# A change to a kernel

A Trainium2 kernel in raw Bass. Each change is traced through the code before it is run; then its result is given, and at the end why.

## The inputs

From the reference program:

~~~python
D_MODEL = 2048
BATCH = 1
SEQ = 256
DEPTH = 1
CHUNK = 64
N_META = 16
LEAD_PAD = CHUNK - N_META
Q_BLOCK = 128
MIX_WIDTH = D_MODEL
RET_WIDTH = MIX_WIDTH // 2
MLA_WIDTH = MIX_WIDTH - RET_WIDTH
RET_HEADS = 8
RET_HEAD_DIM = RET_WIDTH // RET_HEADS
MLA_HEADS = 8
MLA_V_DIM = MLA_WIDTH // MLA_HEADS
MLA_NOPE_DIM = 128
MLA_ROPE_DIM = 64
Q_LORA = 512
KV_LORA = 256
MLA_QK_DIM = MLA_NOPE_DIM + MLA_ROPE_DIM
D_FF = 4 * D_MODEL
ROPE_BASE = 10000.0
EPS = 1e-6
IN_SIZES = [RET_WIDTH, RET_WIDTH, RET_WIDTH, RET_WIDTH, Q_LORA, KV_LORA, MLA_ROPE_DIM]
IN_WIDTH = int(sum(IN_SIZES))
IN_SPLITS = [int(v) for v in np.cumsum(IN_SIZES)[:-1]]
kernel_name = "hymba_retention_mla_streaming_block"
_drawn_inputs = setup_inputs
def setup_inputs(seed: int = 0) -> dict:
    key = jax.random.key(seed)
    ks = jax.random.split(key, 16)
    f32 = jnp.float32
    def w(k, shape, fan_in):
        return jax.random.normal(k, shape, f32) * (fan_in ** -0.5)
    def gain(k, shape):
        return 1.0 + 0.02 * jax.random.normal(k, shape, f32)
    return {
        "x": jax.random.normal(ks[0], (BATCH, SEQ, D_MODEL), f32),
        "meta_tokens": jax.random.normal(ks[1], (N_META, D_MODEL), f32),
        "norm_mix_g": gain(ks[2], (DEPTH, D_MODEL)),
        "w_in": w(ks[3], (DEPTH, D_MODEL, IN_WIDTH), D_MODEL),
        "ret_out_g": gain(ks[4], (DEPTH, RET_WIDTH)),
        "q_norm_g": gain(ks[5], (DEPTH, Q_LORA)),
        "w_uq": w(ks[6], (DEPTH, Q_LORA, MLA_HEADS * MLA_QK_DIM), Q_LORA),
        "kv_norm_g": gain(ks[7], (DEPTH, KV_LORA)),
        "w_uk": w(ks[8], (DEPTH, KV_LORA, MLA_HEADS * MLA_NOPE_DIM), KV_LORA),
        "w_uv": w(ks[9], (DEPTH, KV_LORA, MLA_HEADS * MLA_V_DIM), KV_LORA),
        "mla_out_g": gain(ks[10], (DEPTH, MLA_WIDTH)),
        "w_o": w(ks[11], (DEPTH, MIX_WIDTH, D_MODEL), MIX_WIDTH),
        "norm_mlp_g": gain(ks[12], (DEPTH, D_MODEL)),
        "w_up": w(ks[13], (DEPTH, D_MODEL, D_FF), D_MODEL),
        "w_down": w(ks[14], (DEPTH, D_FF, D_MODEL), D_FF),
        "final_norm_g": gain(ks[15], (D_MODEL,)),
    }
def setup_inputs(seed=0):
    import zlib
    import numpy as np
    out = dict(_drawn_inputs(seed))
    spreads = {}
    factors = {'ret_out_g': 8.0,
     'q_norm_g': 4.841,
     'kv_norm_g': 3.386,
     'mla_out_g': 4.997,
     'norm_mlp_g': 3.66,
     'final_norm_g': 2.751}
    for name, (base, spread) in spreads.items():
        noise = np.random.default_rng([zlib.crc32(name.encode()), seed]).standard_normal(out[name].shape)
        drawn = base * np.exp(spread * noise) if base else spread * noise
        out[name] = __import__('jax').numpy.asarray(drawn.astype(out[name].dtype))
    for name, factor in factors.items():
        out[name] = (out[name] * factor).astype(out[name].dtype)
    return out
~~~

## The kernel

This version passes the check below. Parts that the changes do not touch are left out, as marked.

~~~python
from contextlib import ExitStack
import numpy as np
import concourse.bass as bass
from concourse import mybir
F32 = mybir.dt.float32
F32R = mybir.dt.float32r
ALU = mybir.AluOpType
ACT = mybir.ActivationFunctionType
AX = mybir.AxisListType
P = 128
D = 2048
FRAMES = 256
META = 16
TOK = META + FRAMES
CHUNK = 64
HEADS = 8
HD = 128
NOPE, ROPE = 128, 64
QL, KVL = 512, 256
DFF = 8192
EPS = 1e-6
KT = D // P
W = KT * P
RAWS = 4
PLAN = [("kv", 0), ("kv", 1), *(("cq", k) for k in range(QL // P)), ("kr", 0), ("V", 0)]
for h in range(HEADS):
    PLAN += [("M", h // 2)] * (h % 2 == 0) + [("gate", h - 1)] * (h > 0) + [("q", h), ("k", h), ("v", h)]
PLAN += [("gate", HEADS - 1)]
CHUNK_OF = {name: c for c, name in enumerate(PLAN)}
BLOCK_OF = {name: b for b, name in enumerate(n for n in PLAN if n[0] not in "VM")}
# ... lines 31 to 38 stand in the diff
GROUP = 512
GROUPS = D // GROUP
PER_CHUNK = W // GROUP
HALF_D = SEG // 2
C_SEG = SEG + 2 * HALF_D
# ... lines 44 to 54 left out
PAIR_CHUNKS = [C_MLP + s * C_SEG + SEG + d for s in range(SEGS) for d, (kind, _) in enumerate(down_mix(s)) if kind == "pair"]
PAIR_OF = {c: i for i, c in enumerate(PAIR_CHUNKS)}
# ... lines 57 to 62 stand in the diff
M_R, M_K = 2 * QL, 3 * QL
K_ID, K_CEN, K_ONE, K_DIST, K_MASK, K_LG, K_COSR, K_SINR, K_COSM, K_SINM, K_EPS, K_SEL, K_TAIL = (
    0, 128, 256, 384, 896, 1312, 1320, 1592, 1864, 2136, 2432, 2433, 2435)
K_END = 2437
G_MIX, G_Q, G_KV, G_RET, G_MLA, G_MLP, G_FIN = 0, 16, 20, 22, 30, 38, 54
G_END = 70
# ... lines 69 to 76 left out
mla_s_ps mla_s mla_max mla_exp mla_inv mla_p pt_ps pt_m pt_f mla_o_ps mla_o mla_sq mla_ss mla_ss_ps mla_sd
mla_rstd mla_a mla_hi mla_lo
# ... lines 79 to 85 stand in the diff
w_0a w_0b w_0c w_1a w_1c part_hi part_lo""".split()
def hymba_block(nc, w_in, w_o, w_up, w_down, x_all, x_frames, gains_in, consts_in, gfin_in, out):
    ctx = ExitStack()
    with ctx:
        sem = {n: ctx.enter_context(nc.semaphore(n)) for n in EVENTS}
# ... lines 91 to 95 left out
        def place(name, shape, dt=F32):
            t = nc.alloc_sbuf_tensor_at(name, [P] + shape, dt, offset=here[0])
            size = 4
            for n in shape:
                size *= n
            here[0] += (size + 31) // 32 * 32
            return t
        raw = [place(f"raw{i}", [W]) for i in range(RAWS)]
        hi = [place(f"hi{i}", [W], F32R) for i in range(2)]
        lo = [place(f"lo{i}", [W], F32R) for i in range(2)]
        xs_at = here[0]
        xs = place("xs", [KT, 2 * TOK], F32R)
        hid_at = here[0]
        hid = place("hid", [2 * HEADS, 2 * TOK], F32R)
# ... lines 110 to 118 left out
        gate = place("gate", [FRAMES])
# ... lines 120 to 123 left out
        res = place("res", [TILES, D])
        half_at = here[0]
        half_b = [place(f"half_b{i}", [FRAMES]) for i in range(2)]
        gains = place("gains", [G_END])
# ... lines 128 to 130 left out
        rstdx = place("rstdx", [TOK])
        sum_sq = place("sum_sq", [FRAMES])
# ... lines 133 to 138 stand in the diff
        ones_r = place("ones_r", [P], F32R)
        mu = place("mu", [3])
        assert here[0] <= nc.sbuf_usable_end
        here[0] = hid_at + 2 * KT * TOK * 4
        mla_o = place("mla_o", [HEADS, FRAMES])
# ... lines 144 to 149 left out
        probs = place("probs", [SCORES])
        assert here[0] <= rest_at
# ... lines 152 to 158 stand in the diff
        x_sq = place("x_sq", [KT, TOK])
        here[0] = hid_at + HEADS * 2 * TOK * 4
# ... lines 161 to 174 left out
        pt_m = place("pt_m", [P])
# ... lines 176 to 190 left out
        gfin = place("gfin", [D])
# ... lines 192 to 212 left out
        fin_sq = place("fin_sq", [GROUP])
        here[0] = rstdx_at
        fin_ss = place("fin_ss", [TILES, GROUPS])
        fin_pre = place("fin_pre", [TILES])
# ... lines 217 to 222 left out
        def bank(name):
# ... lines 224 to 230 stand in the diff
        center = consts[:, K_CEN:K_CEN + P]
        ones = consts[:, K_ONE:K_ONE + P]
# ... lines 233 to 238 left out
        eps = consts[:, K_EPS:K_EPS + 1]
# ... lines 240 to 245 left out
        def gain(col):
            return gains[:, bass.ds(col, 1)]
# ... lines 248 to 262 left out
        def _(sp):
            def load(src, c, more=0):
                if c >= RAWS:
                    before = c - (RAWS_MLP if c >= C_MLP + RAWS_MLP else RAWS)
                    sp.wait_ge(sem["lo_ready"], 2 * before + 2 + 2 * more)
                    if before in PAIR_OF:
                        sp.wait_ge(sem["t_4"], PAIR_OF[before] + 1)
                sp.dma_start(raw[raw_of(c)][:], src).then_inc(raw_landed[raw_of(c)], 16)
# ... lines 271 to 288 left out
            sp.dma_start(consts[:], consts_in).then_inc(sem["consts_landed"], 16)
            load(w_in[6], 6)
            load(w_in[7], 7)
# ... lines 292 to 305 stand in the diff
                    load(w_up[SEG * s + j], c0 + j)
                for d in range(2 * HALF_D):
                    load(w_down[2 * HALF_D * s + d], c0 + SEG + d)
                    if s == SEGS - 1 and d == HALF_D:
                        sp.wait_ge(sem["chunk_used"], 2 * (c0 + SEG))
                        sp.dma_start(gfin[:], gfin_in).then_inc(sem["gfin"], 16)
# ... lines 312 to 315 left out
            sp.dma_start(out[:, 1, 0:ACT_SCALED], res[:, 1, 0:ACT_SCALED]).then_inc(sem["stored"], 16)
            sp.wait_ge(sem["fin_dve"], 4)
            sp.dma_start(out[:, 1, ACT_SCALED:], res[:, 1, ACT_SCALED:]).then_inc(sem["stored"], 16)
            sp.wait_ge(sem["stored"], 48)
        @block.tensor
# ... lines 321 to 327 stand in the diff
                    if n % 8 == 0:
                        pe.wait_ge(sem["lo_ready"], 2 * c + n // 8 + 1 + 2 * more)
                    if n == 0 and first and b >= 2:
                        pe.wait_ge(sem["acc_read"], b - 1 + bmore)
                    if ready is not None:
                        ready(k)
                    wh = hi[c % 2][:, k * P:k * P + P]
                    wl = lo[c % 2][:, k * P:k * P + P]
                    end = last and n == KT - 1
                    if end:
                        mm(a[:, FRAMES:], wl, hi_of(k), False, False)
# ... lines 339 to 346 stand in the diff
                return xs[:, k, META:TOK]
            def inside(steps):
                return lambda k: steps[k]() if k in steps else None
# ... lines 350 to 356 left out
            def narrow(name, ready=None):
                c, b = CHUNK_OF[name], BLOCK_OF[name]
                for k in range(KT):
                    if k % 8 == 0:
                        pe.wait_ge(sem["lo_ready"], 2 * c + k // 8 + 1)
                    if k == 0:
                        pe.wait_ge(sem["acc_read"], b - 1)
                    if ready is not None:
                        ready(k)
                    m = narrow_step(c, k, b)
                    if k % 8 == 7:
                        m.then_inc(sem["chunk_used"], 1)
# ... lines 369 to 376 left out
                        m.then_inc(sem["chunk_used"], 1)
                for c in range(2):
                    pe.wait_ge(sem["lo_ready"], 2 * c + 2)
# ... lines 380 to 384 left out
                            m.then_inc(sem["chunk_used"], 1)
                    m.then_inc(sem["chunk_used"], 1)
# ... lines 387 to 395 left out
                pe.wait_ge(sem["lo_ready"], 2 * c + 1)
# ... lines 397 to 403 left out
                m.then_inc(sem["chunk_used"], 1)
                pe.wait_ge(sem["lo_ready"], 2 * c + 2)
# ... lines 406 to 419 left out
                pe.wait_ge(sem["lo_ready"], 2 * c + 2)
# ... lines 421 to 444 left out
                                m.then_inc(sem["chunk_used"], 1)
# ... lines 446 to 453 left out
                pe.wait_ge(sem["mla_o"], h)
# ... lines 455 to 474 left out
                pe.wait_ge(sem["pt_m"], 2 * h + 2)
# ... lines 476 to 480 left out
                   True).then_inc(sem["mla_o_ps"], 1)
# ... lines 482 to 485 left out
                pe.wait_ge(sem["acc_read"], BLOCK_OF["v", g] + 1)
                pe.wait_ge(sem["qn_lo"], p + 1)
                if g:
                    pe.wait_ge(sem["ret_sd"], g)
# ... lines 490 to 504 left out
                   True).then_inc(sem["ret_o_ps"], 1)
            def ret_var(g):
                pe.wait_ge(sem["ones_r"], 1)
                pe.wait_ge(sem["ret_sq_hi"], g + 1)
                pe.wait_ge(sem["ret_sq_lo"], g + 1)
                mm(ps_y[:, 0:FRAMES], ones_r[:], sq_lo[:], True, False)
                mm(ps_y[:, 0:FRAMES], ones_r[:], sq_hi[:], False, True).then_inc(sem["var_ps"], 1)
# ... lines 512 to 528 left out
                mm(ps_kn[:, 0:FRAMES], ones, sum_sq[:]).then_inc(sem["mla_ss_ps"], 1)
            for h in range(HEADS):
# ... lines 531 to 546 left out
                if early:
                    mla_values(h)
                else:
# ... lines 550 to 589 stand in the diff
                elif s == SEGS - 1 and n % 2 == 0:
# ... lines 591 to 593 left out
                else:
                    assert t == 0
# ... lines 596 to 607 stand in the diff
                def mixed_act(n):
# ... lines 609 to 611 left out
                pe.wait_ge(sem["lo_ready"], 2 * c + 1)
# ... lines 613 to 620 left out
                pe.wait_ge(sem["lo_ready"], 2 * c + 2)
# ... lines 622 to 625 left out
                    pe.wait_ge(sem["acc_read"], B_MLP + SEG * (s + 1))
# ... lines 627 to 629 left out
            def quad_chunk(s, c, q, banks, firsts, lasts):
                for j in range(PER_CHUNK):
                    if j % 2 == 0:
                        pe.wait_ge(sem["lo_ready"], 2 * c + j // 2 + 1)
# ... lines 634 to 636 left out
                    if j % 2 == 1:
                        m.then_inc(sem["chunk_used"], 1)
            for s in range(SEGS):
                c0, b0 = C_MLP + s * C_SEG, B_MLP + s * SEG
                def m_parts(k):
                    pe.wait_ge(sem["m_lo"], k + 1)
# ... lines 643 to 656 stand in the diff
                    kind, n = mixes[d]
# ... lines 658 to 678 left out
                            pe.wait_ge(sem["lo_ready"], 2 * c + j // 2 + 1)
# ... lines 680 to 683 left out
        def _(act):
            def copy(o, i):
                return act.activation(o, i, ACT.Copy)
            def split_hi(c, part, more=0):
                if c >= C_END:
                    return
                if part == 0:
                    act.wait_ge(raw_landed[raw_of(c)], 16 * landings(c) + 4 * more)
                act.wait_ge(sem["chunk_used"], 2 * (c - 2) + part + 1 + 2 * more)
                if c in PAIR_OF and part == 1:
                    act.wait_ge(sem["t_2"], PAIR_OF[c] + 1)
                copy(halves(hi, c, part), raw_half(c, part)).then_inc(sem["hi_ready"], 1)
                if c in PAIR_OF and part == 1:
                    act.wait_ge(sem["t_4"], PAIR_OF[c] + 1)
                    act.wait_ge(sem["t_used"], PAIR_OF[c])
                    copy(t_hi[:], t_raw[:]).then_inc(sem["t_hi"], 1)
            def b_copy(c, w, more=0):
                act.wait_ge(sem["chunk_used"], 2 * c + 2 + 2 * more)
                return copy(half_b[w % 2][:], acc_of[0][:, FRAMES:]).then_inc(sem["half_b"], 1)
            acc_of = [None]
            def wide_block(c, b, w, more=0, ahead=True):
                acc_of[0] = acc[b % 2]
                if ahead:
                    split_hi(c + 2, 0, more)
                b_copy(c, w, more)
                if ahead:
                    split_hi(c + 2, 1, more)
            act.dma_start(gains[:], gains_in).then_inc(sem["gains_landed"], 16)
            act.dma_start(x_in[:, 0:2, :], x_all[:, 0:2, :]).then_inc(x_part[0], 16)
            act.wait_ge(sem["meta_pad"], 1)
# ... lines 714 to 721 left out
                                   scale=gain(G_MIX + k)).then_inc(sem["x_hi"], 1)
# ... lines 723 to 746 left out
            act.wait_ge(sem["acc_read"], 2)
# ... lines 748 to 751 left out
                act.wait_ge(sem["acc_read"], BLOCK_OF["cq", k] + 1)
# ... lines 753 to 773 left out
                act.wait_ge(sem["chunk_used"], 2 * c + 2)
                copy(plain[:], a[:, 0:TOK])
                copy(swapped_[0:64, :], a[64:128, 0:TOK])
                copy(swapped_[64:128, :], a[0:64, 0:TOK]).then_inc(sem["acc_read"], 1)
# ... lines 778 to 804 left out
                act.wait_ge(sem["chunk_used"], 2 * c + 2)
# ... lines 806 to 812 left out
                act.wait_ge(sem["acc_read"], BLOCK_OF["q", h] + 1)
# ... lines 814 to 824 left out
            def mla_turned(h):
                act.wait_ge(sem["pt_ps"], h + 1)
                for n in range(2):
                    act.activation(pt_m[0:2 * META, n * CHUNK:(n + 1) * CHUNK], ps_v[0:2 * META, CHUNK:P], ACT.Identity,
                                   scale=consts[0:2 * META, K_TAIL + n:K_TAIL + n + 1]).then_inc(sem["pt_m"], 1)
            def mla_square(h):
                act.wait_ge(sem["mla_o"], h + 1)
                act.activation(t2[:], mla_o[:, h, :], ACT.Square).then_inc(sem["mla_sq"], 1)
            def ret_decay(g):
                if g:
                    act.wait_ge(sem["ret_s"], 2 * g)
# ... lines 836 to 841 stand in the diff
            def ret_root(g):
                act.wait_ge(sem["var_ps"], g + 1)
                act.activation(z[:], ps_y[:, 0:FRAMES], ACT.Sqrt, bias=eps, scale=1.0 / HD).then_inc(sem["ret_sd"], 1)
            def ret_round(g):
                act.wait_ge(sem["ret_a"], g + 1)
                copy(hid[:, g, META:TOK], cen[:]).then_inc(sem["ret_hi"], 1)
            def gate_exp(g):
                act.wait_ge(sem["gate_z"], g + 1)
                act.activation(gate[:], gate_z[:], ACT.Exp, scale=-1.0).then_inc(sem["gate_exp"], 1)
            for h in range(HEADS):
# ... lines 852 to 873 left out
                if early:
                    mla_square(h)
                    split_hi(CHUNK_OF["v", h] + 2, 0)
# ... lines 877 to 887 stand in the diff
            acc_of[0] = acc[BLOCK_OF[LAST] % 2]
            def mla_round(k):
# ... lines 890 to 922 stand in the diff
            def read_out(s, g, names):
                for name in names:
                    copy(kept_of(g, name), prod[name][:]).then_inc(sem["p_read"], 1)
            def square(g, t):
# ... lines 927 to 931 left out
                    act.wait_ge(sem["fin_ss"], TILES * g + t)
                act.activation(fin_sq[:], res[:, t, g * GROUP:(g + 1) * GROUP], ACT.Square,
                               accum_out=fin_ss[:, t, g:g + 1]).then_inc(sem["fin_ss"], 1)
            for s in range(SEGS):
                c0, b0, w0 = C_MLP + s * C_SEG, B_MLP + s * SEG, W_MLP + s * SEG
                for j in range(SEG):
                    n = SEG * s + j
                    pair = (j - PLAIN) // 2
                    acc_of[0] = acc[(b0 + j) % 2]
# ... lines 941 to 951 stand in the diff
                        act.activation(sq[:], r[:], ACT.Square).then_inc(sem["up_sq"], 1)
                        act.activation(act_p[:, slot, 0:FRAMES], r[:], ACT.Square).then_inc(sem["up_hi"], 1)
                    elif s == SEGS - 1:
                        if pair == 0:
                            act.wait_ge(sem["merged"], 2 * STEPS * s)
                        act.activation(t2[:], r[:], ACT.Square).then_inc(sem["up_sq"], 1)
                        act.activation(act_x[:, pair, 0:FRAMES], r[:], ACT.Square).then_inc(sem["up_hi"], 1)
# ... lines 959 to 966 stand in the diff
                    split_hi(c + 2, 0)
                    if d == 0:
                        sums_hi(PAIRS * s + PAIRS - 1)
                    if kind == "second" and n == QUADS - 1:
                        act.wait_ge(sem["chunk_used"], 2 * c + 2)
# ... lines 972 to 976 left out
                        act.wait_ge(sem["chunk_used"], 2 * c + 2)
# ... lines 978 to 992 left out
                act.wait_ge(sem["fin_ss"], TILES * (GROUPS - 1) + t + 1)
                act.wait_ge(sem["fin_pre"], 3)
# ... lines 995 to 1000 left out
        def _(dve):
            def tt(o, a, b, op):
                return dve.tensor_tensor(o, a, b, op)
            def split_lo(c, part, more=0):
                if c >= C_END:
                    return
                p = PAIR_OF.get(c)
                if p is not None:
                    u = raw[raw_of(c)][:].rearrange("p (j f) -> p j f", j=PER_CHUNK)
                    t_of = t_raw[:].rearrange("p (j f) -> p j f", j=3)
                if p is not None and part == 0:
                    dve.wait_ge(raw_landed[raw_of(c)], 16 * landings(c))
                    if p:
                        dve.wait_ge(sem["t_lo"], p)
                    tt(t_of[:, 0:2, :], u[:, 1:3, :], u[:, 2:4, :], ALU.subtract).then_inc(sem["t_31"], 1)
                    dve.wait_ge(sem["t_31"], p + 1)
                    tt(u[:, 2, :], u[:, 1, :], t_of[:, 1, :], ALU.subtract).then_inc(sem["t_2"], 1)
                if p is not None and part == 1:
                    dve.wait_ge(sem["t_2"], p + 1)
                    tt(t_of[:, 2, :], u[:, 0, :], u[:, 2, :], ALU.subtract).then_inc(sem["t_4"], 1)
                dve.wait_ge(sem["hi_ready"], 2 * c + part + 1 + 2 * more)
                tt(halves(lo, c, part), raw_half(c, part), halves(hi, c, part).bitcast(F32),
                   ALU.subtract).then_inc(sem["lo_ready"], 1)
                if p is not None and part == 1:
                    dve.wait_ge(sem["t_hi"], p + 1)
                    tt(t_lo[:], t_raw[:], t_hi[:].bitcast(F32), ALU.subtract).then_inc(sem["t_lo"], 1)
            def sum_ab(o, b, w, wmore=0):
                dve.wait_ge(sem["half_b"], w + 1 + wmore)
                return tt(o, acc[b % 2][:, 0:FRAMES], half_b[w % 2][:], ALU.add)
            def x_rest(k):
                dve.wait_ge(sem["x_hi"], k + 1)
# ... lines 1032 to 1045 left out
                dve.wait_ge(sem["chunk_used"], 2 * c + 2)
                dve.tensor_copy(ckv[:, c, :], acc[c % 2][:, 0:TOK]).then_inc(sem["acc_read"], 1)
# ... lines 1048 to 1124 left out
            dve.wait_ge(sem["acc_read"], BLOCK_OF["kr", 0] + 1)
# ... lines 1126 to 1153 left out
                    dve.wait_ge(sem["chunk_used"], 2 * CHUNK_OF["V", 0] + 2)
# ... lines 1155 to 1195 left out
                dve.wait_ge(sem["acc_read"], BLOCK_OF["k", h] + 1)
# ... lines 1197 to 1204 left out
                dve.wait_ge(sem["chunk_used"], 2 * c + 2)
                tt(rv[:], acc[b % 2][:, 0:TOK], rstdx[:], ALU.mult).then_inc(sem["acc_read"], 1)
# ... lines 1207 to 1233 left out
                dve.wait_ge(sem["mla_o_ps"], h + 1)
                dve.tensor_copy(mla_o[:, h, :], ps_qn[:, 0:FRAMES]).then_inc(sem["mla_o"], 1)
# ... lines 1236 to 1260 left out
            def ret_norm(g):
                dve.wait_ge(sem["gate_exp"], g + 1)
                dve.wait_ge(sem["ret_sd"], g + 1)
                dve.scalar_tensor_tensor(out=gate[:], in0=gate[:], scalar=1.0, in1=z[:], op0=ALU.add,
                                         op1=ALU.mult).then_inc(sem["gate_den"], 1)
                dve.wait_ge(sem["gate_den"], g + 1)
                dve.reciprocal(r[:], gate[:]).then_inc(sem["ret_inv"], 1)
                dve.wait_ge(sem["ret_inv"], g + 1)
                dve.wait_ge(sem["gate"], g + 1)
                dve.scalar_tensor_tensor(out=cen[:], in0=cen[:], scalar=gain(G_RET + g), in1=r[:], op0=ALU.mult,
                                         op1=ALU.mult).then_inc(sem["ret_a"], 1)
            def ret_rest(g):
                dve.wait_ge(sem["ret_hi"], g + 1)
                tt(hid[:, g, TOK + META:], cen[:], hid[:, g, META:TOK].bitcast(F32), ALU.subtract).then_inc(sem["ret_lo"], 1)
# ... lines 1275 to 1277 left out
                sum_ab(gate_z[:], BLOCK_OF["gate", g], HALF_OF["gate", g]).then_inc(sem["acc_read"], 1)
# ... lines 1279 to 1310 left out
            def mla_scale(k):
                tt(mla_o[:, k, :], mla_o[:, k, :], rstd[:], ALU.mult).then_inc(sem["mla_a"], 1)
            def mla_rest(k):
                dve.wait_ge(sem["mla_hi"], k + 1)
                dve.scalar_tensor_tensor(out=hid[:, HEADS + k, TOK + META:], in0=mla_o[:, k, :], scalar=gain(G_MLA + k),
                                         in1=hid[:, HEADS + k, META:TOK].bitcast(F32), op0=ALU.mult,
# ... lines 1317 to 1358 stand in the diff
                   act_w[:, n % PAIRS, 0, P:].bitcast(F32), ALU.subtract).then_inc(sem["s_lo"], 1)
            def mixed_acts(n):
                a0, a1, b0_, b1 = t2[:, 0:P], t2[:, P:], sq[:, 0:P], sq[:, P:]
                tt(sums[:, 0, :], a1, b1, ALU.add).then_inc(sem["s_sum"], 1)
                tt(sums[:, 2, :], a0, a1, ALU.subtract).then_inc(sem["s_sum"], 1)
# ... lines 1364 to 1399 left out
            def group_gain(g):
                dve.wait_ge(sem["gfin"], 16)
                dve.wait_ge(sem["fin_ss"], TILES * (g + 1))
                for t in range(TILES):
                    part = res[:, t, g * GROUP:(g + 1) * GROUP]
                    tt(part, part, gfin[:, g * GROUP:(g + 1) * GROUP], ALU.mult).then_inc(sem["fin_g"], 1)
            merges = 0
            for s in range(SEGS):
                c0, b0, w0 = C_MLP + s * C_SEG, B_MLP + s * SEG, W_MLP + s * SEG
                for j in range(SEG):
                    n = SEG * s + j
                    pair = (j - PLAIN) // 2
# ... lines 1412 to 1417 stand in the diff
                    if j > PLAIN and j % 2 == 0:
                        sums_lo(PAIRS * s + pair - 1)
                    dve.wait_ge(sem["acc_read"], b0 + j + 1)
# ... lines 1421 to 1435 left out
                    if s and j < PLAIN:
                        for _ in range((2, 2, 1, 2, 2, 1, 2, 2)[j]):
                            merge(merges)
# ... lines 1439 to 1445 stand in the diff
                    if d == 0:
                        sums_lo(PAIRS * s + PAIRS - 1)
                    split_lo(c + 2, 1)
                    if kind == "second" and n == QUADS - 1:
                        dve.wait_ge(sem["chunk_used"], 2 * c + 2)
# ... lines 1451 to 1458 left out
                            dve.wait_ge(sem["chunk_used"], 2 * c + 2)
# ... lines 1460 to 1465 left out
                dve.tensor_reduce(fin_pre[:, t:t + 1], fin_ss[:, t, 0:GROUPS - 1], AX.X, ALU.add).then_inc(sem["fin_pre"], 1)
            dve.wait_ge(sem["fin_pre"], 2)
            dve.tensor_scalar(fin_pre[:], fin_pre[:], 1.0 / D, EPS, ALU.mult, ALU.add).then_inc(sem["fin_pre"], 1)
# ... lines 1469 to 1482 left out
        def _(pool):
            def tt(o, a, b, op):
                return pool.tensor_tensor(o, a, b, op)
            pool.memset(sum_sq[:], 0.0).then_inc(sem["meta_pad"], 1)
            def q_cos(h):
                pool.wait_ge(sem["acc_read"], BLOCK_OF["q", h] + 1)
                tt(rq[:], zq[:], cos_r[:, META:], ALU.mult).then_inc(sem["rq_cos"], 1)
            def k_cos(h):
                pool.wait_ge(sem["acc_read"], BLOCK_OF["k", h] + 1)
# ... lines 1492 to 1504 left out
            for h in range(HEADS):
# ... lines 1506 to 1510 left out
                k_cos(h)
# ... lines 1512 to 1529 stand in the diff
    c[:, K_ID:K_ID + P] = np.eye(P)
    c[:, K_CEN:K_CEN + P] = np.eye(P) - 1.0 / P
# ... lines 1532 to 1563 left out
def blocks(w):
    k, n = w.shape
    return w.reshape(k // P, P, n // P, P).transpose(2, 1, 0, 3).reshape(n // P, P, k)
# ... lines 1567 to 1571 left out
def kernel(x, meta_tokens, norm_mix_g, w_in, ret_out_g, q_norm_g, w_uq, kv_norm_g, w_uk, w_uv, mla_out_g, w_o,
# ... lines 1573 to 1602 left out
    frames = rows(a(x)[0].T)
    tokens = np.concatenate([rows(a(meta_tokens).T), frames], 2)
# ... lines 1605 to 1613 stand in the diff
    aps = {n: nc.dram_tensor(n, v.shape, mybir.dt.from_np(v.dtype), kind="ExternalInput").ap() for n, v in ins.items()}
    aps["out"] = nc.dram_tensor("out", (P, TILES, D), F32, kind="ExternalOutput").ap()
# ... lines 1616 to 1618 left out
~~~

## The check

Each version is built for the chip and then run in the instruction-level simulator with its race detector on. The run must end, and the outputs must be finite and agree with the reference within bounds. A version can fail by a data race, a semaphore race, a deadlock, NaN or inf, wrong values, a read of memory that it has not written, or a refusal by the build. The simulator fills memory that was never written with NaN and refuses most reads of bytes that still belong to an earlier tile. The race detector takes semaphore waits and drains, with what follows from them, as order. Queue order serves between TensorE's matmuls and transposes, except in the row-tile case below; on another engine it does not order a compute instruction's write after an earlier compute instruction's read, whatever the distance. It also counts as data races, when nothing orders them, two engines on one PSUM bank and 32-partition quadrant, reads included; two matmuls from different row tiles of one tiling mode into one bank and quadrant; and two Pool instructions in which different Q7 cores both read or both write the same 16 partitions, the cores being counted from each operand's start partition. A wait on an engine's compute instruction covers its earlier compute instructions. Most reads of SBUF or PSUM bytes last written under another tensor's name are refused, padding included.

## Change 1, to the kernel above

~~~diff
--- before.py
+++ after.py
@@ -31,8 +31,8 @@
 HALF_OF = {name: w for w, name in enumerate(n for n in PLAN if n[0] in ("cq", "q", "gate"))}
 LAST = ("gate", HEADS - 1)
 C_GATE7 = CHUNK_OF[LAST]
-C_WO, B_WO, W_WO = len(PLAN), len(BLOCK_OF), len(HALF_OF)
-C_MLP, B_MLP, W_MLP = C_WO + KT, B_WO + KT, W_WO + KT
+C_WO = len(PLAN)
+C_MLP, B_MLP, W_MLP = C_WO + KT, len(BLOCK_OF), len(HALF_OF)
 SEGS = 4
 SEG = DFF // P // SEGS
 TILES = FRAMES // P
@@ -57,6 +57,8 @@
 READ_ORDER = ("p2", "p6", "p1", "p7", "p5", "p4", "p3")
 STEPS = 7
 WO_ORDER = [*range(HEADS - 1), *range(HEADS, 2 * HEADS), HEADS - 1]
+WO_ALL = KT // 2
+WO_PARTS = (KT - WO_ALL) // PER_CHUNK
 PIECES = ((0, 0, 2), (0, 2, 4), (1, 0, 4), (0, 4, 8), (1, 4, 8))
 X_PARTS = ((0, 2), (2, 4), (4, 8), (8, 12), (12, 16))
 ACT_SCALED = 1024
@@ -79,7 +81,7 @@
 rq_sw rq_cos rq_sin rq_ready rk_cos rk_sin rk_ready decay ret_s_ps ret_y_ps ret_s ret_v
 ret_o_ps cen ret_mu ones_r ret_sq ret_sq_hi ret_sq_lo var_ps ret_sd ret_inv ret_a ret_hi ret_lo
 gate_z gate_exp gate_den gate
-x_back wo_res ht_ps ht gfin m_hi m_lo h_sq h_ss h_ss_ps h_sd h_rstd
+x_back wo_ps h_sum ht_ps ht gfin m_hi m_lo h_sq h_ss h_ss_ps h_sd h_rstd
 up_r up_sq up_hi up_lo s_sum s_hi s_lo t_31 t_2 t_4 t_hi t_lo t_used p_read p8_read merged
 dn_ps dn_h fin_ss fin_g fin_pre fin_sd fin_rstd fin_act fin_dve stored
 gains_landed consts_landed table_in
@@ -133,6 +135,7 @@
         rstd = place("rstd", [FRAMES])
         sq_at = here[0]
         sq = place("sq", [FRAMES])
+        diag = sq
         z = place("z", [FRAMES])
         r = place("r", [FRAMES])
         t2 = place("t2", [FRAMES])
@@ -152,7 +155,6 @@
         here[0] = hid_at + (2 * KT * TOK + HEADS * FRAMES) * 4
         decay = place("decay", [D_END])
         ret_v = place("ret_v", [3 * P])
-        h_res = place("h_res", [KT, FRAMES])
         assert here[0] <= rest_at
         here[0] = hid_at
         x_in = place("x_in", [KT, TOK])
@@ -224,7 +226,7 @@
             return ctx.enter_context(nc.psum_tensor(name, [P, 512], F32))
         acc = [bank(f"acc{i}") for i in range(2)]
         ps_qn, ps_qr, ps_kn, ps_v, ps_x, ps_y = (bank(n) for n in ("ps_qn", "ps_qr", "ps_kn", "ps_v", "ps_x", "ps_y"))
-        turned = (ps_qn, ps_qr)
+        wo_acc = ((ps_qn, ps_kn), (ps_v, acc[(BLOCK_OF[LAST] + 1) % 2]), (ps_qr, acc[BLOCK_OF[LAST] % 2]), (ps_x, ps_y))
         prod = {"p1": ps_qr, "p2": ps_kn, "p3": ps_v, "p4": acc[1], "p5": ps_x, "p6": ps_qn, "p7": acc[0], "p8": ps_y}
         tail_acc = {2: (ps_kn, ps_qn), 3: (ps_qr, ps_x)}
         ident = consts[:, K_ID:K_ID + P]
@@ -292,14 +294,12 @@
             with sp.Fori(1, C_WO // 4 - 1) as i:
                 for j in range(4):
                     load(w_in[4 * i + 4 + j], 4 + j, 4 * i)
-            for j in range(4):
+            for j in range(KT):
                 load(w_o[j], C_WO + j)
-            sp.wait_ge(sem["mla_o_ps"], HEADS)
-            sp.wait_ge(sem["ret_o_ps"], HEADS)
-            sp.dma_start(h_res[:], x_frames).then_inc(sem["x_back"], 16)
-            with sp.Fori(1, KT // 4) as i:
-                for j in range(4):
-                    load(w_o[4 * i + j], C_WO + j, 4 * i)
+                if j == 3:
+                    for done in ("mla_o_ps", "ret_o_ps", "gate_exp", "gate"):
+                        sp.wait_ge(sem[done], HEADS)
+                    sp.dma_start(res[:], x_frames).then_inc(sem["x_back"], 16)
             for s in range(SEGS):
                 c0 = C_MLP + s * C_SEG
                 for j in range(SEG):
@@ -321,7 +321,7 @@
         def _(pe):
             def mm(o, l, m, start=True, stop=True):
                 return pe.matmul(o, l, m, start=start, stop=stop)
-            def wide(c, b, wide_of, hi_of, more=0, bmore=0, first=True, last=True, span=(0, KT), ready=None, late=False):
+            def wide(c, b, wide_of, hi_of, more=0, bmore=0, first=True, last=True, span=(0, KT), ready=None):
                 a = acc[b % 2]
                 for n in range(*span):
                     k = n
@@ -339,8 +339,8 @@
                     m = mm(a[:].rearrange("p (a t) -> p a t", a=2), wh, wide_of(k), first and n == 0, end)
                     if not end:
                         m = mm(a[:, FRAMES:], wl, hi_of(k), False, False)
-                    if n % 8 == 7 and not (late and n == 7):
-                        m.then_inc(sem["chunk_used"], 2 if late else 1)
+                    if n % 8 == 7:
+                        m.then_inc(sem["chunk_used"], 1)
             def x_wide(k):
                 return xs[:, k, :].rearrange("p (a t) -> p a t", a=2)[:, :, META:]
             def x_hi(k):
@@ -550,40 +550,70 @@
                     mla_turn(h)
                 if h:
                     ret_var(h - 1)
-                narrow(("v", h), ready=inside({10: mla_total}) if early else None)
+                narrow(("v", h), ready=inside({12: mla_total}) if early else None)
                 if not early:
                     mla_values(h)
             frames(LAST, ready=inside({
                 3: lambda: ret_scores(HEADS - 1), 13: lambda: ret_values(HEADS - 1)}))
-            def hid_wide(k):
-                return hid[:, k, :].rearrange("p (a t) -> p a t", a=2)[:, :, META:]
-            def hid_hi(k):
-                return hid[:, k, META:TOK]
-            def wo_block(j, **more):
-                wide(C_WO + j, B_WO + j, lambda k: hid_wide(WO_ORDER[k]), lambda k: hid_hi(WO_ORDER[k]), **more)
-            def mixed(k, j):
+            def product(o, x, w, first, last):
+                mm(o[:], x[0], w[0], first, False)
+                mm(o[:], x[0], w[1], False, False)
+                return mm(o[:], x[1], w[0], False, last)
+            def unit(c, j):
+                return hi[c % 2][:, j * GROUP:(j + 1) * GROUP], lo[c % 2][:, j * GROUP:(j + 1) * GROUP]
+            def wo_ready(k):
                 tile = WO_ORDER[k]
-                if tile == 3 and j == 1:
-                    ret_var(HEADS - 1)
                 if tile < HEADS:
                     pe.wait_ge(sem["ret_lo"], tile + 1)
                 else:
                     pe.wait_ge(sem["mla_lo"], tile - HEADS + 1)
-            for span in ((0, HEADS - 1), (HEADS - 1, KT - 1), (KT - 1, KT)):
-                for j in range(2):
-                    wo_block(j, span=span, ready=lambda k, j=j: mixed(k, j), late=j == 1)
-            def turn(j):
-                pe.wait_ge(sem["acc_read"], B_WO + j + 1)
-                if j % 4 == 0 and j:
-                    pe.wait_ge(sem["ht"], TILES * (j // 4))
-                for t in range(TILES):
-                    m = pe.transpose(turned[t][:, j % 4 * P:j % 4 * P + P], h_res[:, j, t * P:t * P + P], ident)
-                if j % 4 == 3:
+            def wo_act(k, t):
+                tile = WO_ORDER[k]
+                return (hid[:, tile, META + t * P:META + t * P + P], hid[:, tile, TOK + META + t * P:TOK + META + t * P + P])
+            def wo_turn(g):
+                pe.wait_ge(sem["ht"], TILES * (g + 1))
+                for j in range(PER_CHUNK):
+                    for t in range(TILES):
+                        m = pe.transpose(wo_acc[g][j // 2][:, j % 2 * FRAMES + t * P:j % 2 * FRAMES + t * P + P],
+                                         res[:, t, g * GROUP + j * P:g * GROUP + j * P + P], ident)
                     m.then_inc(sem["ht_ps"], 1)
-            turn(0)
-            for j in range(2, KT):
-                wo_block(j)
-                turn(j - 1)
+            pe.wait_ge(sem["mla_o"], HEADS)
+            pe.wait_ge(sem["mla_sd"], 1)
+            pe.wait_ge(sem["pt_m"], 2 * HEADS)
+            for k in range(WO_ALL):
+                c = C_WO + k
+                wo_ready(k)
+                for g in range(GROUPS):
+                    if g % 2 == 0:
+                        pe.wait_ge(sem["lo_ready"], 2 * c + g // 2 + 1)
+                    for t in range(TILES):
+                        if k == 0 and g == 1 and t == 0:
+                            ret_var(HEADS - 1)
+                            pe.wait_ge(sem["acc_read"], BLOCK_OF[LAST])
+                        if k == 0 and g == 2 and t == 0:
+                            pe.wait_ge(sem["acc_read"], BLOCK_OF[LAST] + 1)
+                        if k == 0 and g == 3 and t == 1:
+                            pe.wait_ge(sem["ret_sd"], HEADS)
+                        m = product(wo_acc[g][t], wo_act(k, t), unit(c, g), k == 0, False)
+                    if g % 2 == 1:
+                        m.then_inc(sem["chunk_used"], 1)
+            for g in range(GROUPS):
+                for n in range(WO_PARTS):
+                    c = C_WO + WO_ALL + WO_PARTS * g + n
+                    k0 = WO_ALL + PER_CHUNK * n
+                    pe.wait_ge(sem["lo_ready"], 2 * c + 2)
+                    for t in range(TILES):
+                        for j in range(PER_CHUNK):
+                            wo_ready(k0 + j)
+                            m = product(wo_acc[g][t], wo_act(k0 + j, t), unit(c, j), False,
+                                        n == WO_PARTS - 1 and j == PER_CHUNK - 1)
+                            if t == TILES - 1 and j == 1:
+                                m.then_inc(sem["chunk_used"], 1)
+                        if n == WO_PARTS - 1 and t == 0:
+                            m.then_inc(sem["wo_ps"], 1)
+                    m.then_inc(sem["chunk_used"], 1)
+                    if n == 0 and g:
+                        wo_turn(g - 1)
             def act_of(s, n, t):
                 if n < PLAIN:
                     tile = act_p[:, n, :]
@@ -596,12 +626,6 @@
                     i = (n - PLAIN) // 2
                     return act_w[:, i, 0, 0:P], act_w[:, i, 1, 0:P]
                 return tile[:, t * P:t * P + P], tile[:, FRAMES + t * P:FRAMES + t * P + P]
-            def product(o, x, w, first, last):
-                mm(o[:], x[0], w[0], first, False)
-                mm(o[:], x[0], w[1], False, False)
-                return mm(o[:], x[1], w[0], False, last)
-            def unit(c, j):
-                return hi[c % 2][:, j * GROUP:(j + 1) * GROUP], lo[c % 2][:, j * GROUP:(j + 1) * GROUP]
             def pair_chunk(s, g, i, c):
                 mix, first, last = 2 * s + g, i == 0, i == PAIRS - 1
                 p, a, b = PAIR_OF[c], PLAIN + 2 * i, PLAIN + 2 * i + 1
@@ -643,14 +667,17 @@
                 if s:
                     pe.wait_ge(sem["p_read"], STEPS * 2 * s - 1)
                 for j in range(SEG):
-                    wide(c0 + j, b0 + j, x_wide, x_hi, ready=m_parts if s == 0 and j == 0 else None)
                     if s == 0 and j == 0:
-                        turn(KT - 1)
-                        pe.wait_ge(sem["h_ss"], KT)
-                        mm(ps_x[:, 0:FRAMES], ones, sum_sq[:]).then_inc(sem["h_ss_ps"], 1)
+                        pe.wait_ge(sem["m_lo"], KT - PER_CHUNK)
+                        wide(c0, b0, x_wide, x_hi, last=False, span=(0, 6))
+                        wo_turn(GROUPS - 1)
+                        wide(c0, b0, x_wide, x_hi, first=False, span=(6, KT), ready=m_parts)
+                        pe.wait_ge(sem["h_ss"], TILES)
+                        mm(ps_qn[:, 0:FRAMES], ones, diag[:]).then_inc(sem["h_ss_ps"], 1)
+                    else:
+                        wide(c0 + j, b0 + j, x_wide, x_hi)
                 cd = c0 + SEG
                 if s == 0:
-                    pe.wait_ge(sem["ht"], TILES * KT // 4)
                     pe.wait_ge(sem["h_sd"], 1)
                 mixes = down_mix(s)
                 for d in range(2 * HALF_D if s < SEGS - 1 else HALF_D):
@@ -836,6 +863,8 @@
                 act.activation(decay[:], dist, ACT.Exp, scale=consts[:, K_LG + g:K_LG + g + 1]).then_inc(sem["decay"], 1)
             def ret_out(g):
                 act.wait_ge(sem["ret_o_ps"], g + 1)
+                if g:
+                    act.wait_ge(sem["ret_lo"], g)
                 copy(cen[:], ps_qr[:, 0:FRAMES]).then_inc(sem["cen"], 1)
                 act.activation(sq[:], ps_qr[:, 0:FRAMES], ACT.Square).then_inc(sem["ret_sq"], 1)
                 act.activation(sq_hi[:], ps_qr[:, 0:FRAMES], ACT.Square).then_inc(sem["ret_sq_hi"], 1)
@@ -877,11 +906,12 @@
                     act.wait_ge(sem["mla_ss_ps"], 1)
                     act.activation(rstd[:], ps_kn[:, 0:FRAMES], ACT.Sqrt, bias=eps,
                                    scale=1.0 / (HEADS * HD)).then_inc(sem["mla_sd"], 1)
+                    ret_round(h - 1)
                     split_hi(CHUNK_OF["v", h] + 2, 1)
                 else:
                     v_block(h)
-                if h:
-                    ret_round(h - 1)
+                    if h:
+                        ret_round(h - 1)
                 if not early:
                     mla_square(h)
             g = HEADS - 1
@@ -890,33 +920,40 @@
                 act.wait_ge(sem["mla_a"], k + 1)
                 act.activation(hid[:, HEADS + k, META:TOK], mla_o[:, k, :], ACT.Identity,
                                scale=gain(G_MLA + k)).then_inc(sem["mla_hi"], 1)
-            for k in range(3):
-                mla_round(k)
             split_hi(C_GATE7 + 2, 0)
-            mla_round(3)
-            mla_round(4)
             ret_out(g)
             b_copy(C_GATE7, HALF_OF[LAST])
-            for k in range(5, HEADS):
-                mla_round(k)
             split_hi(C_GATE7 + 2, 1)
+            ret_root(g)
             gate_exp(g)
-            ret_root(g)
-            ret_round(g)
-            def wo_block(j, j0, more=0):
-                wide_block(C_WO + j0, B_WO + j0, W_WO + j0, more)
-                act.wait_ge(sem["acc_read"], B_WO + j0 + 1 + more)
-                act.activation(sq[:], h_res[:, j, :], ACT.Square).then_inc(sem["h_sq"], 1)
-                act.activation(xs[:, j, META:TOK], h_res[:, j, :], ACT.Identity,
-                               scale=gain(G_MLP + j)).then_inc(sem["m_hi"], 1)
-            def turned_read(n):
-                act.wait_ge(sem["ht_ps"], n + 1)
+            def h_square(g):
                 for t in range(TILES):
-                    copy(res[:, t, n * GROUP:(n + 1) * GROUP], turned[t][:]).then_inc(sem["ht"], 1)
-            for j in range(KT):
-                wo_block(j, j)
-                if j % 4 == 0 and j:
-                    turned_read(j // 4 - 1)
+                    act.wait_ge(sem["ht"], TILES * g + t + 1)
+                    if g or t:
+                        act.wait_ge(sem["h_sq"], TILES * g + t)
+                    act.activation(fin_sq[:], res[:, t, g * GROUP:(g + 1) * GROUP], ACT.Square,
+                                   accum_out=fin_ss[:, t, g:g + 1]).then_inc(sem["h_sq"], 1)
+            def m_round(g):
+                for j in range(PER_CHUNK):
+                    n = PER_CHUNK * g + j
+                    act.wait_ge(sem["ht_ps"], n + 2 - j % 2)
+                    act.activation(xs[:, n, META:TOK], wo_acc[g][j // 2][:, j % 2 * FRAMES:(j % 2 + 1) * FRAMES],
+                                   ACT.Identity, scale=gain(G_MLP + n)).then_inc(sem["m_hi"], 1)
+            for k in range(KT):
+                split_hi(C_WO + k + 2, 0)
+                split_hi(C_WO + k + 2, 1)
+                if k == 1:
+                    ret_round(g)
+                if 1 <= k <= 4:
+                    for n in range(2):
+                        mla_round(2 * k - 2 + n)
+                n, part = divmod(k - WO_ALL, WO_PARTS)
+                if n >= 1 and part == 0:
+                    h_square(n - 1)
+                if n >= 1 and part == 1:
+                    m_round(n - 1)
+            m_round(GROUPS - 1)
+            h_square(GROUPS - 1)
             def sums_hi(n):
                 act.wait_ge(sem["s_sum"], 4 * n + 4)
                 copy(act_w[:, n % PAIRS, 0, P:], sums[:].rearrange("p n t -> p (n t)")).then_inc(sem["s_hi"], 1)
@@ -941,11 +978,13 @@
                     split_hi(c0 + j + 2, 0)
                     if j > PLAIN and j % 2 == 0:
                         sums_hi(PAIRS * s + pair - 1)
+                    if s == 0 and j == 0:
+                        act.wait_ge(sem["h_sq"], TILES * GROUPS)
                     b_copy(c0 + j, w0 + j)
                     split_hi(c0 + j + 2, 1)
                     if s == 0 and j == 0:
                         act.wait_ge(sem["h_ss_ps"], 1)
-                        act.activation(rstd[:], ps_x[:, 0:FRAMES], ACT.Sqrt, bias=eps, scale=1.0 / D).then_inc(sem["h_sd"], 1)
+                        act.activation(rstd[:], ps_qn[:, 0:FRAMES], ACT.Sqrt, bias=eps, scale=1.0 / D).then_inc(sem["h_sd"], 1)
                     act.wait_ge(sem["up_r"], n + 1)
                     if j < PLAIN or j % 2:
                         slot = j if j < PLAIN else PLAIN + pair
@@ -959,8 +998,6 @@
                     else:
                         act.activation(t2[:], r[:], ACT.Square).then_inc(sem["up_sq"], 1)
                         act.activation(act_w[:, pair, 0, 0:P], r[:, 0:P], ACT.Square).then_inc(sem["up_hi"], 1)
-                    if s == 0 and j == 0:
-                        turned_read(GROUPS - 1)
                 cd = c0 + SEG
                 for d, (kind, n) in enumerate(down_mix(s)):
                     c, g = cd + d, d // HALF_D
@@ -1317,42 +1354,57 @@
                                          op1=ALU.subtract).then_inc(sem["mla_lo"], 1)
             g = HEADS - 1
             c = CHUNK_OF["v", g]
-            split_lo(c + 2, 0)
             ret_norm(g - 1)
             dve.wait_ge(sem["mla_sd"], 1)
             dve.reciprocal(rstd[:], rstd[:]).then_inc(sem["mla_rstd"], 1)
             dve.wait_ge(sem["chunk_used"], 2 * c + 2)
             tt(rv[:], acc[BLOCK_OF["v", g] % 2][:, 0:TOK], rstdx[:], ALU.mult).then_inc(sem["acc_read"], 1)
-            dve.wait_ge(sem["mla_rstd"], 1)
-            for k in range(3):
-                mla_scale(k)
+            ret_rest(g - 1)
+            split_lo(c + 2, 0)
             ret_in(g)
             split_lo(c + 2, 1)
-            ret_rest(g - 1)
-            for k in range(3, HEADS):
-                mla_scale(k)
             split_lo(C_GATE7 + 2, 0)
             sum_ab(gate_z[:], BLOCK_OF[LAST], HALF_OF[LAST]).then_inc(sem["acc_read"], 1)
             ret_sq_rest(g)
-            for k in range(HEADS):
-                mla_rest(k)
             split_lo(C_GATE7 + 2, 1)
-            ret_norm(g)
-            ret_rest(g)
-            def residual(n, b, res_ready):
-                dve.wait_ge(res_ready[0], res_ready[1])
-                tt(h_res[:, n, :], acc[b % 2][:, 0:FRAMES], t2[:], ALU.add).then_inc(sem["acc_read"], 1)
-            def wo_block(j, j0, m=0):
-                split_lo(C_WO + j0 + 2, 0, m)
-                residual(j, B_WO + j0, (sem["wo_res"], j + 1))
-                split_lo(C_WO + j0 + 2, 1, m)
-                dve.wait_ge(sem["m_hi"], j + 1)
-                dve.scalar_tensor_tensor(out=xs[:, j, TOK + META:], in0=h_res[:, j, :], scalar=gain(G_MLP + j),
-                                         in1=xs[:, j, META:TOK].bitcast(F32), op0=ALU.mult,
-                                         op1=ALU.subtract).then_inc(sem["m_lo"], 1)
-            with dve.Fori(0, KT // 4) as i:
-                for j in range(4):
-                    wo_block(4 * i + j, j, 4 * i)
+            dve.wait_ge(sem["mla_rstd"], 1)
+            def h_add(g):
+                for t in range(TILES):
+                    if t == 0:
+                        dve.wait_ge(sem["wo_ps"], g + 1)
+                    else:
+                        dve.wait_ge(sem["chunk_used"], 2 * (C_WO + WO_ALL + WO_PARTS * (g + 1)))
+                    part = res[:, t, g * GROUP:(g + 1) * GROUP]
+                    tt(part, wo_acc[g][t][:], part, ALU.add).then_inc(sem["ht"], 1)
+            def m_rest(g):
+                for j in range(PER_CHUNK):
+                    n = PER_CHUNK * g + j
+                    dve.wait_ge(sem["m_hi"], n + 2 - j % 2)
+                    dve.scalar_tensor_tensor(out=xs[:, n, TOK + META:], scalar=gain(G_MLP + n),
+                                             in0=wo_acc[g][j // 2][:, j % 2 * FRAMES:(j % 2 + 1) * FRAMES],
+                                             in1=xs[:, n, META:TOK].bitcast(F32), op0=ALU.mult,
+                                             op1=ALU.subtract).then_inc(sem["m_lo"], 1)
+            for k in range(KT):
+                split_lo(C_WO + k + 2, 0)
+                if k == 0:
+                    for n in range(HEADS):
+                        mla_scale(n)
+                if k == 1:
+                    ret_norm(g)
+                split_lo(C_WO + k + 2, 1)
+                if k == 2:
+                    ret_rest(g)
+                if 2 <= k <= 5:
+                    for n in range(2):
+                        mla_rest(2 * k - 4 + n)
+                n, part = divmod(k - WO_ALL, WO_PARTS)
+                if n >= 1 and part == 1:
+                    m_rest(n - 1)
+                if n >= 0 and part == 1:
+                    if n == 0:
+                        dve.wait_ge(sem["x_back"], 16)
+                    h_add(n)
+            m_rest(GROUPS - 1)
             def sums_lo(n):
                 dve.wait_ge(sem["s_hi"], n + 1)
                 tt(act_w[:, n % PAIRS, 1, P:], sums[:].rearrange("p n t -> p (n t)"),
@@ -1412,6 +1464,12 @@
                     split_lo(c0 + j + 2, 0)
                     sum_ab(z[:], b0 + j, w0 + j).then_inc(sem["acc_read"], 1)
                     if s == 0 and j == 0:
+                        dve.wait_ge(sem["h_sq"], TILES * GROUPS)
+                        dve.tensor_reduce(fin_pre[:], fin_ss[:], AX.X, ALU.add).then_inc(sem["h_sum"], 1)
+                        dve.wait_ge(sem["h_sum"], 1)
+                        for t in range(TILES):
+                            dve.tensor_scalar(diag[:, t * P:t * P + P], ident, fin_pre[:, t:t + 1], None,
+                                              ALU.mult).then_inc(sem["h_ss"], 1)
                         dve.wait_ge(sem["h_sd"], 1)
                         dve.reciprocal(rstd[:], rstd[:]).then_inc(sem["h_rstd"], 1)
                         dve.wait_ge(sem["h_rstd"], 1)
@@ -1439,7 +1497,7 @@
                             merges += 1
                 cd = c0 + SEG
                 if s == 0:
-                    dve.wait_ge(sem["ht"], TILES * KT // 4)
+                    dve.wait_ge(sem["ht"], TILES * GROUPS)
                 for d, (kind, n) in enumerate(down_mix(s)):
                     c, g = cd + d, d // HALF_D
                     split_lo(c + 2, 0)
@@ -1512,18 +1570,6 @@
                 mla_sum(h)
             gate_norm(HEADS - 1)
             gate_mul(HEADS - 1)
-            def res_sum(n, w, wm, done):
-                pool.wait_ge(sem["half_b"], w + 1 + wm)
-                tt(t2[:], half_b[w % 2][:], h_res[:, n, :], ALU.add).then_inc(done, 1)
-            pool.wait_ge(sem["mla_ss_ps"], 1)
-            pool.memset(sum_sq[:], 0.0).then_inc(sem["meta_pad"], 1)
-            pool.wait_ge(sem["meta_pad"], 2)
-            pool.wait_ge(sem["x_back"], 16)
-            with pool.Fori(0, KT // 4) as i:
-                for j in range(4):
-                    res_sum(4 * i + j, W_WO + j, 4 * i, sem["wo_res"])
-                    pool.wait_ge(sem["h_sq"], 4 * i + j + 1)
-                    tt(sum_sq[:], sum_sq[:], sq[:], ALU.add).then_inc(sem["h_ss"], 1)
 def constants():
     f = np.float32
     c = np.zeros((P, K_END), f)
@@ -1605,9 +1651,11 @@
     g = [a(norm_mix_g)[0], a(q_norm_g)[0], a(kv_norm_g)[0], a(ret_out_g)[0], a(mla_out_g)[0], a(norm_mlp_g)[0],
          a(final_norm_g)]
     gains = np.concatenate([v.reshape(-1, P).T for v in g], 1)
-    out_proj = blocks(a(w_o)[0].reshape(KT, P, D)[WO_ORDER].reshape(D, D))
+    wo = a(w_o)[0].reshape(KT, P, GROUPS, GROUP)[WO_ORDER]
+    late = wo[WO_ALL:].reshape(WO_PARTS, PER_CHUNK, P, GROUPS, GROUP).transpose(3, 0, 2, 1, 4)
+    out_proj = np.concatenate([wo[:WO_ALL].reshape(WO_ALL, P, W), late.reshape(KT - WO_ALL, P, W)])
     ins = {"w_in": stream_in, "w_o": out_proj, "w_up": up, "w_down": down,
-           "x_all": tokens, "x_frames": frames, "gains_in": gains, "consts_in": constants(),
+           "x_all": tokens, "x_frames": a(x)[0].reshape(TILES, P, D).transpose(1, 0, 2), "gains_in": gains, "consts_in": constants(),
            "gfin_in": np.broadcast_to(a(final_norm_g)[None], (P, D))}
     ins = {n: np.ascontiguousarray(v) for n, v in ins.items()}
     nc = bacc.Bacc("TRN2", target_bir_lowering=False, num_devices=1)
~~~

### Trace

**1. Hunks.**
- Constants: B_MLP = len(BLOCK_OF), W_MLP = len(HALF_OF); WO_ALL = 8, WO_PARTS = 2; `wo_res` out, `wo_ps`, `h_sum` in.
- SBUF: `diag = sq`; `h_res` removed.
- PSUM: `turned` replaced by `wo_acc`, over all eight banks.
- SP: w_o loads unrolled; `x_frames` now lands in `res`.
- PE: `late` removed; `mla_total` at step 12; output projection and `wo_turn` rewritten; `h_ss_ps` matmul reads `diag`, writes `ps_qn`.
- ACT: wait in `ret_out`; `ret_round` moved; tail reordered; `h_square`, `m_round` added.
- DVE: tail reordered; `h_add`, `m_rest`, `fin_pre` reduce, `diag` added.
- Pool: residual loop and second memset removed.
- Host: w_o and x layouts.

**2. Numbers.** PLAN has 8 + 4 + 7 + 24 + 1 = 44 entries, so C_WO = 44, C_GATE7 = 43, ("v", 7) = 42, C_MLP = 60. Five entries are V or M, so BLOCK_OF[LAST] = 38, B_MLP = 39. `wo_acc` = (qn, kn), (v, acc1), (qr, acc0), (x, y). Increments: `chunk_used` 2 per chunk in both PE loops; `ht` 8; `ht_ps` 16; `m_hi`, `m_lo` 16; `wo_ps` 4. Every new wait value is within these totals.

**3. Bank entry at k = 0.** qn: `mla_o` ≥ 8. kn: `mla_sd` ≥ 1. v: `pt_m` ≥ 16. acc1: `acc_read` ≥ 38, the `rv` read of block 37. acc0: `acc_read` ≥ 39, from `sum_ab`, behind `half_b`. y: `ret_sd` ≥ 8. qr: `ret_var(7)` waits on `ret_sq_hi` ≥ 8, the last of `ret_out`'s three reads. The readers of ps_x and the body of `ret_in` are left out.

**4. Cycle in the tail?** ACT `split_hi(45, 1)` needs `chunk_used` ≥ 88, the end of chunk 43. `ret_root(7)` needs `ret_var(7)`, which PE issues after g = 0 of chunk 44; that needs `lo_ready` ≥ 89, `ret_sq_hi` and `ret_sq_rest(7)`, all issued ahead of anything that depends on chunk 44. `split_hi(46, 0)` needs 89, after g = 1. DVE's `mla_scale` follows `split_lo(46, 0)`; ACT's `mla_round(0)` comes after `split_hi(47, 1)`, needing only chunk 45. PE k = 7 needs `mla_lo` ≥ 1, given at DVE k = 2. Tile 7 (WO_ORDER[15]) gets `ret_lo` = 8 at DVE k = 2. No wait points backwards.

**5. Late phase.** c = 52 + 2g + n. ACT `split_hi(c+2, 0)` needs the j = 1, t = 1 increment, after which units 0 and 1 are unused. `h_add(0)` at DVE k = 9 waits `wo_ps` ≥ 1 and `chunk_used` ≥ 108, the end of chunk 53. `wo_turn(0)` follows chunk 54, whose `lo` halves come from DVE k = 8. `m_round(0)` at ACT k = 11 follows `split_hi(57, 1)`, needing chunk 55. For g = 3: DVE k = 15 runs `m_rest(2)`, `h_add(3)`; PE waits `m_lo` ≥ 12, runs six steps on `lo_ready` ≥ 121, turns, then needs `m_lo` 7 to 16. ACT `m_round(3)` needs `ht_ps` 16, which the turn gives. This closes without a cycle.

**6. Turn banks.** The transposes overwrite `wo_acc[g]` behind `ht` ≥ 2(g+1), after both `h_add` reads. Steps j = 0, 1 use bank 0 of the pair, j = 2, 3 bank 1. `m_round` waits n + 2 − j%2: for g = 0 the values are 2, 2, 4, 4, so a bank is read only when both of its turns are complete. `m_rest` uses the same values on `m_hi`, so ACT has left that bank. While DVE reads bank 0, ACT reads bank 1. The Trainium skill, PSUM — Partial Sum Buffer, counts two readers of one bank and quadrant as a collision; none arises. Each DVE instruction has one PSUM input.

**7. Accumulation bits.** Each group owns a whole bank, with `start` at k = 0 only. `ret_var(7)` writes ps_y before g = 3 starts there. MLP block 39 uses acc1 (group 1) behind `m_lo` ≥ 12, which also covers acc0 (group 2) for block 40. Its wait `acc_read` ≥ 38 is met. The turn inside the split `wide` writes ps_x and ps_y, not acc1. `ps_qn` for `h_ss_ps` was last read at `m_lo` 2.

**8. `res`.** SP's DMA waits on `mla_o_ps`, `ret_o_ps`, `gate_exp`, `gate` ≥ 8, all reachable with chunks ≤ 47 loaded; `load(48)` is next needed at ACT k = 2. `gate` must not depend on it: `gate_mul` and the aliasing of `res` are left out. `h_add` waits `x_back` ≥ 16. `h_square` and the turns read `res` behind `ht`. Later writes to `res` come after PE passes `h_ss`, behind `h_sq` ≥ 8.

**9. `fin_ss`, `fin_pre`, `fin_sq`.** `fin_ss` and `fin_pre` sit at `rstdx_at`. The last printed read of `rstdx` is DVE's `rv` multiply, before `h_add`, and `h_square` waits on `ht`. All eight columns are written before the reduce (`h_sq` ≥ 8); `h_sum` orders the pointer read. The reduce gives [P, 2] from [P, 2, 4]. `fin_sq` rewrites are chained by `h_sq`. What shares bytes with `fin_sq` is left out; the added `act.wait_ge(sem["h_sq"], TILES * GROUPS)` precedes `b_copy`.

**10. `diag`.** `sq` was last read by `ret_sq_rest(7)` (body left out), which precedes `split_lo(45, 1)`; later DVE waits on `hi_ready` follow from PE's use of that half, so the read is covered. `ones`ᵀ·diag gives, in column t·128 + i, the sum of squares of token i in tile t, on all partitions. ACT's next write of `sq` is behind `up_r`, after `h_sd`.

**11. `z`, `gate`, `cen`, `r`.** `gate_exp(7)` writes `gate`, `ret_root(7)` writes `z`; the readers in `ret_norm(6)` are covered through `ret_round(6)`, which waits `ret_a` ≥ 7 earlier on ACT. `ret_out(7)` writes `cen` behind the new `ret_lo` ≥ 7. With `ret_round(6)` now before `split_hi(44, 1)` and `ret_rest(6)` before `split_lo(44, 0)`: `ret_norm(6)` needs `ret_var(6)`, issued before `narrow(("v", 7))`; `mla_total` at step 12 stands behind the waits for chunk 42's halves. In DVE k = 1, `ret_norm(7)` is self-chained.

**12. `xs` and removed waits.** `m_round` overwrites `xs` behind `ht_ps`, a PE increment later than all reads in chunk 43. PE's dropped `ht` wait guarded the `turned` reads; ps_x and ps_y are now covered by `m_parts` reaching 16. The removed memset served only the Pool sum. `mla_scale` is behind `mla_rstd`; the later `rstd` write on ACT follows `mla_a` ≥ 8.

**13. Layout.** `late` transposes to (g, n, P, j, GROUP), chunk index 2g + n, matching `unit(c, j)` with k0 + j. `x_frames` is [P, TILES, D] as `res`. The turn yields feature 128n + partition by token, matching `gain(G_MLP + n)`.

**14. Weighing.** The printed lines show no unordered access, cycle or wrong index. The riskiest new access is the DMA into `res`, closed by the four waits before `sp.dma_start(res[:], x_frames)`; next is the entry into ps_x at k = 0, whose earlier readers are left out. The forecast is a pass.

Verdict before the run: it passes the check (chance of passing: 62 in 100).

### Result

The version passed the check. It also gave the right result on a Trainium2 chip.

## Why change 1 passed

A near version failed with a data race:

~~~text
PsumBankConflict: PSUM bank conflict (core 0): DVE READ(ps_qn) and the earlier Activation READ(ps_qn) both use PSUM bank 2, partitions 0-31, and nothing orders them: the earlier instruction is Activation instruction #362 and engine DVE is only synchronized with Activation instructions through #361.
Prior Instruction I-8049 : ACT Activation wait:S[ht_ps]>=2 out=[dt.float32r@xs_57_set+560:[[8704, 128], [1, 256]]] in=[dt.float32@ps_qn_set+256:[[512, 128], [1, 256]], 0, dt.float32@gains_71_set+39:[[70, 128], [1, 1]], 0] func=ActivationFunctionType.Identity  update:S[m_hi]++1
[cut]
~~~

From that version to this one:

~~~diff
--- before.py
+++ after.py
@@ -937,5 +937,5 @@
                 for j in range(PER_CHUNK):
                     n = PER_CHUNK * g + j
-                    act.wait_ge(sem["ht_ps"], n + 1)
+                    act.wait_ge(sem["ht_ps"], n + 2 - j % 2)
                     act.activation(xs[:, n, META:TOK], wo_acc[g][j // 2][:, j % 2 * FRAMES:(j % 2 + 1) * FRAMES],
                                    ACT.Identity, scale=gain(G_MLP + n)).then_inc(sem["m_hi"], 1)
@@ -1380,5 +1380,5 @@
                 for j in range(PER_CHUNK):
                     n = PER_CHUNK * g + j
-                    dve.wait_ge(sem["m_hi"], n + 1)
+                    dve.wait_ge(sem["m_hi"], n + 2 - j % 2)
                     dve.scalar_tensor_tensor(out=xs[:, n, TOK + META:], scalar=gain(G_MLP + n),
                                              in0=wo_acc[g][j // 2][:, j % 2 * FRAMES:(j % 2 + 1) * FRAMES],
~~~

The tightest place is the turned PSUM banks. `wo_turn` packs steps j = 0, 1 into one bank of `wo_acc[g]`, and both `m_round` (ScalarE) and `m_rest` (VectorE) read it. The rule comes from the Trainium skill, PSUM — Partial Sum Buffer, and the message agrees: two engines on one bank and quadrant collide, even as two readers of disjoint columns.

In the message, `ht_ps>=2`, `ps_qn_set+256`, `gains_71_set+39` (G_MLP + 1) and `xs_57_set+560` (544 + 16) identify `m_round` at n = 1. The VectorE instruction is cut, but the printed code leaves one candidate: `h_add(0)` reads `ps_qn` before the turn, and `m_rest` at n = 1 waits for that ScalarE read, so it is `m_rest` at n = 0, whose wait `m_hi` ≥ n + 1 = 1 covers only ScalarE's n = 0 read, #361. The line `dve.wait_ge(sem["m_hi"], n + 2 - j % 2)` gives 2, 2, 4, 4 for g = 0, so VectorE enters a bank after both ScalarE reads of it.

The same expression on `ht_ps` keeps ScalarE off a bank until both turns have written it. For g = 0 to 2, the `chunk_used` wait in `split_hi` already covers the whole turn. For g = 3 it does not, so this wait is needed there; that conflict alone was not run.

The trace in hindsight. Step 6 decided it: the waits 2, 2, 4, 4 on `ht_ps` and `m_hi` are the lines the near version lacked. Step 14 ranked the DMA into `res` as riskiest, while the near version broke at the turned banks.

Several steps rested on left-out lines: step 3 (readers of ps_x, `ret_in`), step 8 (`gate_mul`, aliasing of `res`, its later writers), step 9 (bytes shared with `fin_sq`), step 10 (`ret_sq_rest`) and step 11 (`early` at h = 7, the waits of `mla_total`). The simulator pass settles these for the checker, and the chip run separately gave the right result.

To carry over. When several results are packed into column ranges of one PSUM bank and two engines read them, check that each wait covers the other engine's last access to that bank and quadrant, not just to the columns being read.
